# A change to a kernel

A Trainium2 kernel in raw Bass. Each change is traced through the code before it is run; then its result is given, and at the end why.

## The inputs

From the reference program:

~~~python
D_MODEL = 1024
BATCH = 1
SEQ = 256
DEPTH = 1
RET_HEADS = 4
RET_HEAD_DIM = D_MODEL // 2 // RET_HEADS
RET_WIDTH = RET_HEADS * RET_HEAD_DIM
RET_CHUNK = 128
DN_HEADS = 4
DN_HEAD_DIM = D_MODEL // 2 // DN_HEADS
DN_WIDTH = DN_HEADS * DN_HEAD_DIM
DN_CHUNK = 64
CONV_WIDTH = 4
ROPE_THETA = 10000.0
N_GROUPS = 4
EXPERTS_PER_GROUP = 8
N_EXPERTS = N_GROUPS * EXPERTS_PER_GROUP
TOP_K = 2
D_EXPERT = D_MODEL // 2
N_MOD = 6
NORM_EPS = 1e-6
IN_COLS = 4 * RET_WIDTH + 4 * DN_WIDTH + 2 * DN_HEADS
N_MIXERS = 4
EPS = 1e-6
POOL_WINDOWS = (2, 4, 8, 16)
POOL_GROUP = D_MODEL // len(POOL_WINDOWS)
S5_GROUP = 16
S5_GROUPS = D_MODEL // S5_GROUP
S5_STATE = 64
S5_DT_MIN = 1e-3
S5_DT_MAX = 1e-1
LRU_WIDTH = D_MODEL
LRU_BLOCKS = 4
LRU_BLOCK = LRU_WIDTH // LRU_BLOCKS
LRU_CONV = 4
LRU_C = 8.0
SB_HEADS = 16
SB_HEAD_DIM = D_MODEL // SB_HEADS
SB_Q_BLOCK = 128
FFN_HIDDEN = 2816
FFN_CONV = 3
_drawn_inputs = setup_inputs
def setup_inputs(seed=0):
    out = dict(first_inputs(seed))
    for name, value in second_inputs(seed + 1).items():
        if name != "x":
            out[name + "_2"] = value
    return out
def setup_inputs(seed=0):
    import zlib
    import numpy as np
    out = dict(_drawn_inputs(seed))
    spreads = {}
    factors = {'norm1_w': 3.449,
     'dn_norm_w': 4.595,
     'norm2_w': 3.37,
     'b_group': 23.52,
     'b_expert': 4.678,
     'final_norm_w': 102.77,
     'norm_mix_g_2': 74.585,
     'norm_ffn_g_2': 17.694,
     'pool_b_2': 123.33,
     'ffn_conv_b_2': 34.54}
    for name, (base, spread) in spreads.items():
        noise = np.random.default_rng([zlib.crc32(name.encode()), seed]).standard_normal(out[name].shape)
        drawn = base * np.exp(spread * noise) if base else spread * noise
        out[name] = __import__('jax').numpy.asarray(drawn.astype(out[name].dtype))
    for name, factor in factors.items():
        out[name] = (out[name] * factor).astype(out[name].dtype)
    return out
~~~

## The kernel

This version passes the check below. Parts that the changes do not touch are left out, as marked.

~~~python
from contextlib import ExitStack
import numpy as np
import concourse.bass as bass
from concourse import mybir
ALU = mybir.AluOpType
ACT = mybir.ActivationFunctionType
AX = mybir.AxisListType.X
F32 = mybir.dt.float32
F32R = mybir.dt.float32r
I32 = mybir.dt.int32
# ... lines 11 to 16 stand in the diff
MIDDLE = NE // 2
SMALL_LOADS = 12 * 16
WINDOWS = (2, 4, 8, 16)
SECOND = 1
FIRST = (0, 2)
class Tally:
    def __init__(self, sem):
        self.sem, self.n, self.at = sem, 0, {}
    def up(self, *name):
        self.n += 1
        if name:
            self.at[name] = self.n
        return self.sem, 1
    def now(self):
        return self.sem, self.n
    def of(self, *name):
        return self.sem, self.at[name]
class Banks:
    def __init__(self):
        self.turn, self.count, self.kept, self.at = 0, [0] * 8, set(), {}
# ... lines 37 to 41 left out
    def take(self, name, keep):
        while self.turn % 8 in self.kept:
            self.turn += 1
        b = self.turn % 8
        self.turn += 1
        self.count[b] += 1
        self.at[name] = (b, self.count[b])
        if keep:
            self.kept.add(b)
        return b, self.count[b]
class Slots:
    def __init__(self):
        self.count, self.at, self.before, self.inside = {}, {}, {}, {}
    def place(self, name, s, transfers=1):
        self.count[s] = self.count.get(s, 0) + transfers
        self.before[name] = self.inside.get(s)
        self.inside[s] = name
        self.at[name] = (s, self.count[s])
class Route:
    def __init__(self, sem, p, jobs, done, bank_free, banks):
        self.p, self.jobs = p, jobs
        self.mm = done
        self.high_rows, self.low_rows, self.spread_ready = (sem(p + n) for n in ("high_rows", "low_rows", "spread_ready"))
        self.picked, self.silu_done = sem(p + "picked"), sem(p + "silu_done")
        self.bank_free, self.banks = bank_free, banks
    def drained(self, *name):
        b, k = self.banks.at[name]
        return self.bank_free[b], k
# ... lines 70 to 73 left out
def constants():
    p = np.arange(128)
    out = {}
    out["ident"] = np.eye(128)
    out["sel"] = np.repeat((p[:, None] % 32 == 0) * 1.0, 128, axis=1)
    out["nhalf"] = np.full((128, 1), -0.5)
# ... lines 80 to 92 stand in the diff
    for h in range(4):
# ... lines 94 to 106 stand in the diff
    t = np.arange(256)[None, :]
    parts = []
    for w in WINDOWS:
        count = np.minimum(t + 1, w)
        band = np.where((t - s >= 0) & (t - s < w), 1.0 / count, 0.0) - (t == s)
        u = t[:, 128:]
        own = np.where((u - (s + 128) >= 0) & (u - (s + 128) < w), 1.0 / w, 0.0) - (u == s + 128)
        parts += [band, own]
    return np.ascontiguousarray(np.concatenate(parts, axis=1), np.float32)
def layout():
    at, out = 0, {}
# ... lines 118 to 121 left out
def program(nc, I, out):
    where, n_const = layout()
    ctx = ExitStack()
    with ctx:
        def sb(name, shape, dt=F32):
            return ctx.enter_context(nc.sbuf_tensor(name, shape, dt))
        def sem(name):
            return ctx.enter_context(nc.semaphore(name))
        C = sb("consts", [128, 258])
# ... lines 131 to 143 left out
        S = sb("S", [128, 3322])
# ... lines 145 to 148 left out
        def sa(name, shape):
            return room_a.enter_context(nc.sbuf_tensor(name, shape, F32))
        arena = sa("arena", [128, 3, 4096])
        proj = sa("proj", [128, 5, 2, 512])
        with ExitStack() as room_q:
            RQ = room_q.enter_context(nc.sbuf_tensor("RQ", [128, 8, 256], F32))
        RQr = room_a.enter_context(nc.sbuf_tensor("RQ_r", [128, 8, 256], F32R))
# ... lines 156 to 162 stand in the diff
        room_a.close()
        AH, AL = (sb(k, [128, 22, 256], F32R) for k in ("act_h", "act_l"))
        WH, WL = (sb(k, [128, 2, 2048], F32R) for k in ("w_h", "w_l"))
        HH, HL = (sb(k, [128, 8, 256], F32R) for k in ("h_h", "h_l"))
        held = nc.dram_tensor("held", (128, 1024), F32, kind="Internal").ap()
        held_r = nc.dram_tensor("held_r", (128, 1280), F32, kind="Internal").ap()
        PS = [ctx.enter_context(nc.psum_tensor(f"ps{i}", [128, 512], F32)) for i in range(8)]
        def cst(name):
            a, n = where[name]
            return C[:, a:a + n] if a < 258 else CB[:, a - 258:a - 258 + n]
# ... lines 173 to 190 left out
        def mid(ap, n=2):
            return ap.unsqueeze(1).to_broadcast([128, n, ap.shape[1]])
        def v4(ps):
            return ps[:, :].rearrange("p (h i) -> p h i", h=4)
# ... lines 195 to 199 left out
            return ap.to_broadcast([128, *shape])
        def tok(n):
# ... lines 202 to 217 stand in the diff
        VBT = qkv[:, 8:12, :].rearrange("p a b -> p (a b)").rearrange(by_heads, n=2, h=4)
        SQ = MX[:, :, :].rearrange("p n (a t) -> p (n a) t", t=256)
# ... lines 220 to 223 left out
        first_at = where["incl"][0] - 258
        w2_first = [CB[:, first_at:first_at + 1024], CB[:, first_at + 1024:first_at + 2048], gates[:, 1, :],
# ... lines 226 to 279 left out
        rows = hT[:, 5, :]
# ... lines 281 to 298 left out
        sv, both = small(2), small(4).rearrange("p (n q) -> p n q", n=2)
# ... lines 300 to 309 left out
        mm, vd, ad, gd = (Tally(sem(n)) for n in ("matmuls_done", "vector_done", "scalar_done", "gpsimd_done"))
        bank_free = [sem(f"bank_free{b}") for b in range(8)]
        banks = Banks()
        slots = [ring[:, i, :] for i in range(R)] + [arena[:, i, :] for i in range(3)]
        slot_full = [sem(f"slot_full{s}") for s in range(R + 3)]
        half_full = [sem(f"half_full{s}") for s in range(R + 3)]
# ... lines 316 to 326 left out
        def part_views(s):
            kind, i, half = parts[s]
# ... lines 329 to 342 left out
        first_a, first_b, second_in = sem("first_down_a"), sem("first_down_b"), sem("second_down")
# ... lines 344 to 352 left out
        def drained(*name):
            b, k = banks.at[name]
            return bank_free[b], k
        (const_in, stacks_in, mods_in, consts2_in, x_in, early_in, small_in, gains_in,
         stored) = (sem(n) for n in ("const_in", "stacks_in", "mods_in", "consts2_in", "x_in", "early_in", "small_in",
                                     "gains_in", "stored"))
        ada_half = sem("ada_half")
        crep_ready, rows_ready, qk_ready, vn_ready, dn_rows, x1_ready = (
            sem(n) for n in ("crep_ready", "rows_ready", "qk_ready", "vn_ready", "dn_rows", "x1_ready"))
        chosen, places_ready, ffn_rows, split_ready, act_ready = (
            sem(n) for n in ("chosen", "places_ready", "ffn_rows", "split_ready", "act_ready"))
        silu_c, qkv_act, qk_squared, softplus_step, qk_exp, exp_decay, head_sq = (
            sem(n) for n in ("silu_c", "qkv_act", "qk_squared", "softplus_step", "qk_exp", "exp_decay", "head_sq"))
        gate_exp, second_sq, mix_rows, w_high, tap_ready, act_high = (
            sem(n) for n in ("gate_exp", "second_sq", "mix_rows", "w_high", "tap_ready", "act_high"))
        pow_ready, gate_rows, decay_ready, masked_ready, rotated, ret_rows, z_weighted, angles = (
# ... lines 369 to 374 stand in the diff
        split_high, split_low, rows_high, rows_low, mixed_high, gate2_in = (
            sem(n) for n in ("split_high", "split_low", "rows_high", "rows_low", "mixed_high", "gate2_in"))
        first_sq, third_sq, weighted_half, pool_scaled = (sem(n) for n in ("first_sq", "third_sq", "weighted_half", "pool_scaled"))
        main = Route(sem, "", [(e, 0) for e in range(NE)], mm, bank_free, banks)
        more = Route(sem, "more_", [(e, blk) for e in range(NE) for blk in range(1, NBLK)],
                     Tally(sem("more_matmuls_done")), [sem(f"more_bank_free{b}") for b in range(8)], Banks())
        more_full, more_used = [sem(f"more_full{i}") for i in range(3)], {}
        more_vd = Tally(sem("more_vector_done"))
        spilled, restored = sem("spilled"), sem("restored")
        more_places_ready, more_shares_ready = sem("more_places_ready"), sem("more_shares_ready")
        def tensor_program(pe):
            def take(*name, keep=False):
                b, k = banks.take(name, keep)
                if k > 1:
                    pe.wait_ge(bank_free[b], k - 1)
                return PS[b]
            def turn_over(n):
                b = banks.next()
                if banks.count[b]:
                    pe.wait_ge(bank_free[b], banks.count[b])
                for _ in range(n):
                    pe.matmul(PS[b][:, 0:256], ident, C[:, 0:256], start=True, stop=True)
            def four(name, lhs, rhs, keep=False):
                ps = take(*name, keep=keep)
# ... lines 399 to 404 stand in the diff
                    i = pe.transpose(ps[:, h * 128:(h + 1) * 128], src(h), ident)
                i.then_inc(*mm.up(*name))
            def four_chunks(ps, s, n, kind, first=False, final=False):
                half = parts[s][2]
                _, high, low = part_views(s)
                w = (low if kind == 1 else high).rearrange("p (k c) -> p k c", k=4)
                for k in range(4):
                    rows_k = hTr[:, 4 * half + k, tok(n)] if kind == 2 else row_high[half][:, k, tok(n)]
# ... lines 413 to 448 left out
            pe.transpose(ps[:, 0:56], stacks[0:56, 0, :], ident[0:56, 0:56]).then_inc(*mm.up("cols"))
# ... lines 450 to 501 left out
            pe.wait_ge(consts2_in, 16)
            for n in range(2):
                i = pe.matmul(ps[:, 8 * n:8 * n + 8], ab_turned[:, tok(n)], cst("ab_sum"), start=True, stop=True)
            i.then_inc(*mm.up("ab_sum"))
# ... lines 506 to 576 left out
            def queries(n):
                if n == 0:
                    pe.wait_ge(qk_ready, 2)
                four(("att", n), lambda h: qkv[:, 4 + h, tok(n)], lambda h: qkv[:, h, tok(n)])
            for n in range(2):
                four(("bt", n), lambda h: BR[:, n, h, :], lambda h: ident)
            pe.wait_ge(qk_ready, 1)
            for n in range(2):
# ... lines 585 to 601 stand in the diff
                    ada(7)
                elif level == 2:
                    project(3)
                elif level == 3:
                    project(5)
                elif level == 4:
# ... lines 608 to 610 left out
                elif level == 6:
                    project(6)
                for n in range(2):
# ... lines 614 to 622 stand in the diff
                    project(4)
                    ada(4)
                elif level == 3:
                    ada(5)
                elif level == 4:
                    turn_rotated(1)
                    ada(6)
                elif level == 5:
# ... lines 631 to 637 left out
            pe.wait_ge(*drained("xt", 6, 0))
            pe.wait_ge(*drained("xt", 6, 1))
# ... lines 640 to 747 left out
            def places():
# ... lines 749 to 817 left out
        def tensor_experts(pe, E, acc, low, high, aside, before_first, behind_first):
            end = NE if E is main else high
            def take(*name, keep=False):
                b, k = E.banks.take(name, keep)
                if k > 1:
                    pe.wait_ge(E.bank_free[b], k - 1)
                return PS[b]
# ... lines 825 to 836 left out
            def up(i):
                u1, half1, full1 = expert_weights(E, "w1", i)
                u3, half3, full3 = expert_weights(E, "w3", i)
                ps = take("up", i)
                for k in range(8):
                    if k % 4 == 0:
                        pe.wait_ge(*E.drained("pick", i // 2, k // 4))
                        pe.wait_ge(*(half1 if k == 0 else full1))
                    pe.matmul(ps[0:SLOTS, :], XTe[i % 2][:, k, :], u1[:, k, :], start=(k == 0), stop=(k == 7))
                    if k % 4 == 0:
                        pe.wait_ge(*(half3 if k == 0 else full3))
                    t = pe.matmul(ps[64:64 + SLOTS, :], XTe[i % 2][:, k, :], u3[:, k, :], start=(k == 0), stop=(k == 7))
                    if k == 3:
                        t.then_inc(*E.mm.up("up_half", i))
                t.then_inc(*E.mm.up("up", i))
# ... lines 852 to 882 left out
            def combine_last(i):
                pe.wait_ge(*E.drained("down", i))
                for n in range(2):
                    for j in range(2):
                        own = slice(64 * j, 64 * j + 64)
# ... lines 888 to 915 left out
        def tensor_last(pe, take, turn_over):
# ... lines 917 to 992 left out
            for h in range(22, 33):
                wh = WH[:, h % 2, :].rearrange("p (c n) -> p c n", c=2)
                wl = WL[:, h % 2, :].rearrange("p (c n) -> p c n", c=2)
                turns = [(k, a) for k in range(2) for a in range(4)]
# ... lines 997 to 1008 left out
        def vector_program(ve):
            pow_at = [0]
            def full(*name):
                ve.wait_ge(*mm.of(*name))
                return PS[banks.at[name][0]]
            def free(*name):
                return bank_free[banks.at[name][0]], 1
# ... lines 1016 to 1029 left out
            def lower(s):
                src, high, low = part_views(s)
                ve.wait_ge(split_high, s + 1)
                ve.tensor_tensor(low, src, high.bitcast(F32), ALU.subtract).then_inc(split_low, 1)
# ... lines 1034 to 1081 left out
            ve.tensor_copy(ab, full("ab_sum")[:, 0:16].rearrange("p (n h) -> p n h", n=2)).then_inc(*free("ab_sum"))
            ve.wait_ge(*drained("ab_sum"))
            ve.wait_ge(early_in, 48)
            ve.tensor_tensor(z, ab[:, :, 0:4], mid(dtb), ALU.add).then_inc(*vd.up("z"))
# ... lines 1086 to 1094 left out
            ve.scalar_tensor_tensor(gl, z, -1.0, mid(eal), ALU.mult, ALU.mult).then_inc(*vd.up())
# ... lines 1096 to 1108 left out
            ve.wait_ge(exp_decay, 1)
            ve.tensor_tensor(BE, EG, beta, ALU.mult).then_inc(*vd.up())
            for n in range(2):
# ... lines 1112 to 1114 left out
                for h in range(4):
                    i = ve.tensor_scalar(DEC[:, n, h, :], ps[:, h * 128:(h + 1) * 128], GC[:, n, h:h + 1], 0.0,
                                         ALU.subtract, ALU.min)
                i.then_inc(*free("dec", n))
# ... lines 1119 to 1130 stand in the diff
                    ve.wait_ge(*mm.of("rq", 1, 1))
                ve.tensor_tensor(WT[:, h, 0:256], ps[:, 0:256], dec_r[:, h, :], ALU.mult)
                ve.tensor_tensor(WT[:, h, 256:384], ps[:, 256:384], dec_r[:, h, 0:128],
# ... lines 1134 to 1139 stand in the diff
                ve.tensor_reduce(ss[:, 4 * n + 4:4 * n + 8], junk, AX, ALU.add).then_inc(*vd.up("head_sum", turn))
            def head_scale(turn, n, o):
                r4 = rr[:, 4 * n + 4:4 * n + 8]
# ... lines 1143 to 1153 stand in the diff
            queries(0)
            lower(2)
            for level in range(1, 7):
                if level == 1:
# ... lines 1158 to 1172 stand in the diff
                    lower(5)
                elif level == 3:
                    gate_total(4)
                    gate_total(5)
                elif level == 5:
# ... lines 1178 to 1184 left out
            ve.tensor_tensor(UK, v4(ps), DEC[:, 0, :, 127:128].to_broadcast([128, 4, 128]), ALU.mult).then_inc(*free("u0"))
            head_sums(1, 0, mixed(0, 0))
            head_scale(1, 0, OR[0])
            ve.tensor_copy(ST, v4(full("st"))).then_inc(*free("st"))
            lower(8)
            ve.tensor_tensor(VN, v4(full("vn")), heads_bc(BE[:, 1, :]), ALU.mult).then_inc(*free("vn"))
            ve.wait_ge(*drained("vn"))
            ve.tensor_tensor(VN, VBT[:, 1], VN, ALU.subtract).then_inc(vn_ready, 1)
# ... lines 1193 to 1195 left out
            ve.tensor_copy(U1, v4(full("u1"))).then_inc(*free("u1"))
            ve.wait_ge(ret_rows, 2)
            ve.tensor_tensor(OR[1], v4(full("oq")), heads_bc(EG[:, 1, :]), ALU.mult).then_inc(*free("oq"))
# ... lines 1199 to 1201 left out
            ve.tensor_tensor(OR[1], OR[1], v4(ps), ALU.add).then_inc(*free("o1"))
            column_total(4)
            def mixed_low(n, g):
                ps = full("m_turned", n, g)
                ve.wait_ge(mixed_high, 2 * g + n + 1)
                ve.tensor_tensor(hTr[:, 4 * g:4 * g + 4, tok(n)], ps[:, :].rearrange("p (c t) -> p c t", c=4),
                                 row_high[g][:, :, tok(n)].bitcast(F32), ALU.subtract).then_inc(*free("m_turned", n, g))
# ... lines 1209 to 1274 left out
            ve.tensor_tensor(sc_g, sc_g, mid(cst("rev4")), ALU.mult).then_inc(*vd.up())
# ... lines 1276 to 1314 left out
            def places():
# ... lines 1316 to 1318 left out
                    ve.tensor_scalar(Q[i], cst("places"), slot[:, k, n:n + 1], cst("ids")[:, i:i + 1], ALU.is_equal,
                                     ALU.mult).then_inc(places_ready, 1)
# ... lines 1321 to 1323 left out
                ve.tensor_scalar(of_block(row_of, 0), ps[:, 0:NE], SPARE, None, ALU.add).then_inc(*free("places", 0))
# ... lines 1325 to 1331 left out
                    ve.tensor_scalar(Q[i], cst("places"), slot[:, k, n:n + 1], gate[:, k, n:n + 1], ALU.is_equal,
                                     ALU.mult).then_inc(shares_ready, 1)
# ... lines 1334 to 1343 left out
                    ve.tensor_scalar(Q[i], cst("places"), slot[:, k, n:n + 1], cst("ids")[:, i:i + 1], ALU.is_equal,
                                     ALU.mult).then_inc(more_places_ready, 1)
# ... lines 1346 to 1350 left out
                    ve.tensor_scalar(Q[i], cst("places"), slot[:, k, n:n + 1], gate[:, k, n:n + 1], ALU.is_equal,
                                     ALU.mult).then_inc(more_shares_ready, 1)
# ... lines 1353 to 1411 left out
        def vector_experts(ve, E, end, aside, places, gate_values, behind_first, middle):
            def full(*name):
                ve.wait_ge(*E.mm.of(*name))
                return PS[E.banks.at[name][0]]
            def free(*name):
                return E.bank_free[E.banks.at[name][0]], 1
            def up(i):
                ps = full("up", i)
                ve.wait_ge(E.silu_done, i + 1)
                if i > 1:
                    ve.wait_ge(*E.mm.of("turn_h", i - 2))
                ve.tensor_tensor(HD[i % 2], SL[i % 2], ps[64:64 + SLOTS, :], ALU.mult).then_inc(*free("up", i))
# ... lines 1424 to 1438 left out
            def low_part(i):
                for j in range(2):
                    own, other = slice(64 * j, 64 * j + 64), slice(64 - 64 * j, 128 - 64 * j)
# ... lines 1442 to 1592 left out
        def scalar_program(ac):
            def full(*name):
                ac.wait_ge(*mm.of(*name))
                return PS[banks.at[name][0]]
            def free(*name):
                return bank_free[banks.at[name][0]], 1
# ... lines 1599 to 1612 left out
            def ada(j):
# ... lines 1614 to 1625 left out
                else:
                    ac.copy(dst, ps[:, :]).then_inc(*free("ada", j))
# ... lines 1628 to 1634 left out
            for g in range(2):
                for n in range(2):
                    ac.wait_ge(*drained("x_turned", n, g))
                ac.copy(row_high[g], hT[:, 4 * g:4 * g + 4, :]).then_inc(rows_high, 1)
            def higher(s):
                kind, i, _ = parts[s]
                src, high, _ = part_views(s)
                ac.wait_ge(*filled((kind, i)))
                if s > 1:
                    ac.wait_ge(*mm.of("part", s - 2))
                ac.copy(high, src).then_inc(split_high, 1)
# ... lines 1646 to 1656 left out
            ac.wait_ge(*drained("ab_sum"))
# ... lines 1658 to 1675 left out
            ac.activation(EG, GC, ACT.Exp).then_inc(exp_decay, 1)
            higher(1)
            for n in range(2):
                ac.wait_ge(*drained("dec", n))
                ac.activation(DEC[:, n], DEC[:, n], ACT.Exp).then_inc(exp_decay, 1)
# ... lines 1681 to 1689 left out
            def turn_rotated(seg):
                for n in range(2):
                    ps = full("rq", seg, n)
                    ac.copy(RQ[:, 4 * seg:4 * seg + 4, tok(n)], v4(ps)).then_inc(*free("rq", seg, n))
            def head_squares(junk, o):
                ac.activation(junk, o, ACT.Square).then_inc(head_sq, 1)
            def retained(n):
# ... lines 1697 to 1699 left out
                ac.copy(OR[n], v4(ps)).then_inc(*free("ret", n))
# ... lines 1701 to 1708 left out
            ac.copy(KT, v4(full("kt"))).then_inc(*free("kt"))
            for level in range(1, 7):
                for n in range(2):
# ... lines 1712 to 1718 stand in the diff
                    higher(4)
                    project(0, 0)
# ... lines 1721 to 1723 left out
                elif level == 3:
# ... lines 1725 to 1740 left out
            def turn_mixed(n, g):
                ps = full("m_turned", n, g)
                ac.copy(row_high[g][:, :, tok(n)], ps[:, :].rearrange("p (c t) -> p c t", c=4)).then_inc(mixed_high, 1)
# ... lines 1744 to 1753 left out
            ac.copy(OR[0], v4(full("o0"))).then_inc(*free("o0"))
# ... lines 1755 to 1765 left out
            def turned(n):
                ps = full("x1_turned", n, 0)
                ac.copy(hT[:, 0:4, tok(n)], ps[:, :].rearrange("p (c t) -> p c t", c=4)).then_inc(*free("x1_turned", n, 0))
# ... lines 1769 to 1788 left out
            def aside(i):
# ... lines 1790 to 1794 left out
                if i == FIRST_GAIN - 2:
                    ac.wait_ge(gains_in, 64)
                    ac.wait_ge(gains_zeroed, 2)
                    ac.copy(gain_parts[0:4, :], gain_in).then_inc(gains_high, 1)
                q = i - FIRST_GAIN
                if 0 <= q < 8:
                    row = GAINS[q // 2][1]
                    ac.copy(row[:, col_range(q % 2)], full("gain", q)[:, :]).then_inc(*free("gain", q))
# ... lines 1803 to 1821 left out
        def scalar_experts(ac, E, end, aside, middle):
            def up(i):
                ac.wait_ge(*E.mm.of("up", i))
                ps = PS[E.banks.at["up", i][0]]
                if i > 1:
                    ac.wait_ge(*E.drained("up", i - 2))
                ac.activation(SL[i % 2], ps[0:SLOTS, :], ACT.Silu).then_inc(E.silu_done, 1)
            def high(i):
# ... lines 1830 to 1832 left out
                for j in range(2):
                    own = slice(64 * j, 64 * j + 64)
# ... lines 1835 to 1852 left out
        def scalar_last(ac, full, free, row_squares):
# ... lines 1854 to 1863 left out
            def mix(n):
                ac.wait_ge(*vd.of("norms", n))
                ac.wait_ge(second_sq, n + 1)
                ac.activation(MX[:, n, :], V[n], ACT.Copy, scale=both[:, n, 1:2]).then_inc(mix_rows, 1)
            def high(h):
# ... lines 1869 to 1873 left out
                ac.copy(dst, src).then_inc(w_high, 1)
# ... lines 1875 to 1889 left out
            for n in range(2):
                for g in range(2):
                    ps = full("f_turned", n, g)
                    ac.copy(HH[:, 4 * g:4 * g + 4, tok(n)], ps[:, :].rearrange("p (c t) -> p c t", c=4)).then_inc(act_high, 1)
# ... lines 1894 to 1905 left out
            def act_top(h):
                ac.wait_ge(gated, h + 1)
                ac.copy(AH[:, h, :], TH[:, 2 * (h % 4), :]).then_inc(act_high, 1)
# ... lines 1909 to 1926 left out
        def gpsimd_program(po):
            def power(scale, eps_val, src, tmp):
                m, y, _ = tmp
                po.tensor_scalar(m, src, scale, eps_val, ALU.mult, ALU.add).then_inc(*gd.up())
                po.wait_ge(*gd.now())
# ... lines 1932 to 1934 left out
                power(1.0 / 1024, 1e-6, ss[:, n:n + 1], [q[:, 0:1] for q in tms[n]])
            def head_power(turn, n):
# ... lines 1937 to 1942 stand in the diff
                row_power("x_sq", n, n=n)
            po.wait_ge(*vd.of("gates"))
# ... lines 1945 to 1947 left out
            po.wait_ge(*mm.of("dn", 2, 3))
            for g in range(2):
# ... lines 1950 to 1964 stand in the diff
            def rotate(seg, n):
                pv = proj[:, seg, n, :].rearrange("p (h a f) -> p h a f", h=4, a=2)
                x1, x2 = pv[:, :, 0, :], pv[:, :, 1, :]
                cb, sb_ = mid(cs[:, n, :], 4), mid(sn[:, n, :], 4)
# ... lines 1969 to 1973 left out
                for q, (xa, tr) in enumerate(((x1, cb), (x2, sb_), (x2, cb), (x1, sb_))):
                    po.tensor_tensor(rt[q], xa, tr, ALU.mult).then_inc(*gd.up())
                po.wait_ge(*gd.now())
                po.tensor_tensor(x1, rt[0], rt[1], ALU.subtract)
# ... lines 1978 to 1983 left out
            def weight_z(n):
                po.wait_ge(*drained("proj", 4, n))
# ... lines 1986 to 1991 stand in the diff
            PI = 3.1415925
            po.wait_ge(small_in, SMALL_LOADS)
            po.tensor_copy(posf, posi[:, :]).then_inc(*gd.up())
            po.wait_ge(consts2_in, 16)
            po.wait_ge(*gd.now())
            for n in range(2):
                po.tensor_scalar(ang[:, n, :], cst("freq"), posf[:, n:n + 1], None, ALU.mult).then_inc(*gd.up())
            po.wait_ge(*gd.now())
            po.tensor_scalar(kk_, ang, float(1 / (2 * np.pi)), None, ALU.mult).then_inc(*gd.up())
            po.wait_ge(*gd.now())
            po.tensor_scalar(kk_, kk_, MAGIC, None, ALU.add).then_inc(*gd.up())
            po.wait_ge(*gd.now())
            po.tensor_scalar(kk_, kk_, -MAGIC, None, ALU.add).then_inc(*gd.up())
            for cc in (C1, C2, C3):
                po.wait_ge(*gd.now())
                po.tensor_scalar(cs, kk_, -cc, None, ALU.mult).then_inc(*gd.up())
                po.wait_ge(*gd.now())
                po.tensor_tensor(ang, ang, cs, ALU.add).then_inc(*gd.up())
            po.wait_ge(*gd.now())
            po.tensor_scalar(ang, ang, PI, -PI, ALU.min, ALU.max).then_inc(angles, 1)
# ... lines 2012 to 2018 stand in the diff
                    rotate(0, 1)
                elif level == 3:
# ... lines 2021 to 2031 left out
            for j in range(4):
                po.tensor_scalar(rows[:, 64 * j:64 * j + 64], cst("places")[:, 0:64], 64.0 * j, None, ALU.add).then_inc(rows_made, 1)
# ... lines 2034 to 2037 left out
            po.tensor_tensor(gain_sel, ident[64:128, 64:68].unsqueeze(2).to_broadcast([64, 4, 128]),
                             ident[64:128, 96:100].unsqueeze(2).to_broadcast([64, 4, 128]), ALU.add).then_inc(gains_zeroed, 1)
# ... lines 2040 to 2054 left out
        def sync_program(sp):
            def used(name):
                if name == ("high",):
                    return mm.of("wo", 1, 1)
                kind, i = name
# ... lines 2060 to 2068 left out
            def used_half(name):
                kind = name[0]
# ... lines 2071 to 2099 left out
            load_in("dn", 2, 3072)
            sp.wait_ge(ab_zeroed, 1)
# ... lines 2102 to 2108 stand in the diff
            small_load(gates[:, 0, :], I["b_ada"][0, 2048:3072].partition_broadcast(128))
            small_load(WR[:, :, 0:4], I["w_group"][0].rearrange("(p c) n -> p c n", c=8))
            small_load(WR[:, :, 4:36], I["w_expert"][0].rearrange("(p c) n -> p c n", c=8))
            small_load(rb[:, 0:4], I["b_group"][0, :].partition_broadcast(128))
            small_load(rb[:, 4:36], I["b_expert"][0, :].partition_broadcast(128))
            cw2 = I["ffn_conv_w_2"].rearrange("l k (m p) -> (l k m) p", p=128)
            small_load(stacks[0:96, 1, :], cw2[0:96, :])
            small_load(stacks[0:36, 2, :], cw2[96:132, :])
            small_load(stacks[36:80, 2, :], I["ffn_conv_b_2"].rearrange("l (m p) -> (l m) p", p=128))
# ... lines 2118 to 2132 left out
            for i in range(2):
                sp.dma_start(bias2[64 * i:64 * i + 64, :],
                             I["b_ada"][0, 5120 + 512 * i:5632 + 512 * i].partition_broadcast(64)).then_inc(gate2_in, 16)
            load_ada(11)
# ... lines 2137 to 2143 stand in the diff
            def expert(kind, e):
                w, c = chunks[kind]
                return w[e].rearrange("(p c) n -> p c n", c=c)
# ... lines 2147 to 2182 left out
            sp.dma_start(CB[:, first_at:first_at + 2048].rearrange("p (a b) -> p a b", b=1024), w2_src[:, 0:2, :]).then_inc(first_a, 16)
# ... lines 2184 to 2191 left out
            with sp.If(some > 0):
# ... lines 2193 to 2205 left out
                def load_more(s, i):
                    kind = ("w1", "w3", "w2")[s]
                    src = expert(kind, more.jobs[i][0])
                    if i:
                        sp.wait_ge(*more.mm.of("down" if kind == "w2" else "up", i - 1))
# ... lines 2211 to 2230 left out
            sp.dma_start(slots[s][:, 0:1536], I["late"]).then_inc(slot_full[s], 16)
            sp.dma_start(slots[s][:, 2048:4096].rearrange("p (a b) -> p a b", b=256),
                         I["pool_w_2"][0].rearrange("g (c p) d -> p (g c) d", p=128)).then_inc(slot_full[s], 16)
# ... lines 2234 to 2301 left out
~~~

## The check

Each version is built for the chip and then run in the instruction-level simulator with its race detector on. The run must end, and the outputs must be finite and agree with the reference within bounds. A version can fail by a data race, a semaphore race, a deadlock, NaN or inf, wrong values, a read of memory that it has not written, or a refusal by the build. The simulator fills memory that was never written with NaN and refuses most reads of bytes that still belong to an earlier tile.

## Change 1, to the kernel above

~~~diff
--- before.py
+++ after.py
@@ -11,6 +11,7 @@
 U32 = mybir.dt.uint32
 R = 4
 SLOTS = 64
+HALF = 64
 NBLK = 256 // SLOTS
 NE = 32
 SPARE = 9999.0
@@ -80,13 +81,21 @@
     out["eps"] = np.full((128, 1), 1e-6)
     out["strict"] = (p[:, None] < p[None, :]) * 1.0
     out["ones"] = np.ones((128, 128))
+    freq = np.float32(10000.0) ** (-np.arange(0, 128, 2, dtype=np.float32) / np.float32(128))
+    out["freq"] = np.tile(freq[None], (128, 1))
+    out["rev4"] = np.tile(np.arange(4, 0, -1)[None], (128, 1))
+    out["rev8"] = np.tile(np.arange(8, 0, -1)[None], (128, 1))
+    out["places"] = np.tile((np.arange(128) % SLOTS)[None], (128, 1))
+    out["ids"] = np.stack([p, p + 128, p, p + 128], axis=1) - SPARE
+    out["ab_sum"] = (p[:, None] % 32 == np.arange(8)[None, :]) * 1.0
     out["incl"] = (p[:, None] <= p[None, :]) * 1.0
-    masks = []
-    for level in range(7):
+    masks, q, own = [], p[:, None] % HALF, np.arange(HALF)[None, :]
+    for level in range(6):
         b = 1 << level
-        same = (p[:, None] // (2 * b)) == (p[None, :] // (2 * b))
-        masks.append(same & ((p[:, None] // b) % 2 == 0) & ((p[None, :] // b) % 2 == 1))
+        same = (q // (2 * b)) == (own // (2 * b))
+        masks.append(same & ((q // b) % 2 == 0) & ((own // b) % 2 == 1))
     out["masks"] = np.concatenate(masks, axis=1) * 1.0
+    out["ident_half"] = (q == own) * 1.0
     i = np.arange(256)
     rel = (i[None, :] - p[:, None]).astype(np.float64)
     dec = []
@@ -94,13 +103,6 @@
         lg = np.log1p(-(2.0 ** (-5.0 - h)))
         dec.append(np.where(rel >= 0, np.exp(lg * np.maximum(rel, 0)), 0.0) * 128.0 ** -0.5)
     out["decay"] = np.concatenate(dec, axis=1)
-    freq = np.float32(10000.0) ** (-np.arange(0, 128, 2, dtype=np.float32) / np.float32(128))
-    out["freq"] = np.tile(freq[None], (128, 1))
-    out["rev4"] = np.tile(np.arange(4, 0, -1)[None], (128, 1))
-    out["rev8"] = np.tile(np.arange(8, 0, -1)[None], (128, 1))
-    out["places"] = np.tile((np.arange(128) % SLOTS)[None], (128, 1))
-    out["ids"] = np.stack([p, p + 128, p, p + 128], axis=1) - SPARE
-    out["ab_sum"] = (p[:, None] % 32 == np.arange(8)[None, :]) * 1.0
     return {k: np.ascontiguousarray(v, np.float32) for k, v in out.items()}
 def late_constants():
     s = np.arange(128)[:, None]
@@ -156,7 +158,7 @@
         with ExitStack() as room_h:
             hT = room_h.enter_context(nc.sbuf_tensor("hT", [128, 8, 256], F32))
         hTr = room_a.enter_context(nc.sbuf_tensor("hT_r", [128, 8, 256], F32R))
-        CB = sa("consts2", [128, n_const - 258])
+        CB = sa("consts2", [128, where["incl"][0] - 258 + 2048])
         part_ = sa("part", [128, 2, 512])
         stacks = sa("stacks", [128, 3, 128])
         WR = sa("WR", [128, 8, 36])
@@ -202,16 +204,20 @@
             return slice(n * 128, (n + 1) * 128)
         ident, incl, strict, ones = cst("ident"), cst("incl"), cst("strict"), cst("ones")
         eps, sel, half = cst("eps"), cst("sel"), cst("nhalf")
-        masks = cst("masks").rearrange("p (l i) -> p l i", l=7)
+        masks = cst("masks").rearrange("p (l i) -> p l i", l=6)
         dec_r = cst("decay").rearrange("p (h i) -> p h i", h=4)
         pool_ = arena[:, :, :].rearrange("p a b -> p (a b)")
         D9 = [pool_[:, 1024 * i:1024 * i + 1024].rearrange("p (n h i) -> p n h i", n=2, h=4) for i in range(9)]
-        DEC, BT, ATT, AT, PM = D9[0:5]
-        LT, XM, XT = D9[5:7], D9[7], D9[8]
+        DEC, BT, ATT, XT = D9[0], D9[1], D9[2], D9[8]
+        def half_blocks(i):
+            return pool_[:, 512 * i:512 * i + 512].rearrange("p (n h i) -> p n h i", n=2, h=4)
+        AT, ATL, PM, XM, XTD = half_blocks(6), half_blocks(7), half_blocks(8), half_blocks(14), half_blocks(15)
+        LT = [half_blocks(10), half_blocks(11)]
+        TOP, LOW = slice(0, HALF), slice(HALF, 128)
         qkv = pool_[:, 9216:12288].rearrange("p (m t) -> p m t", m=12)
-        U0, UK = PM[:, 0], PM[:, 1]
+        U0, UK = D9[4][:, 0], D9[4][:, 1]
         U1 = UK
-        ST, VN = LT[0][:, 0], LT[0][:, 1]
+        ST, VN = D9[5][:, 0], D9[5][:, 1]
         by_heads = "p (n h i) -> p n h i"
         GR = RQ[:, 0:4, :].rearrange("p a b -> p (a b)").rearrange(by_heads, n=2, h=4)
         BR = RQ[:, 4:8, :].rearrange("p a b -> p (a b)").rearrange(by_heads, n=2, h=4)
@@ -369,6 +375,7 @@
             sem(n) for n in ("pow_ready", "gate_rows", "decay_ready", "masked_ready", "rotated", "ret_rows",
                              "z_weighted", "angles"))
         ab_zeroed, chunk_ready_a, chunk_ready_v = sem("ab_zeroed"), sem("chunk_ready_a"), sem("chunk_ready_v")
+        diagonal_ready = sem("diagonal_ready")
         rows_made, gated, router_scaled, h2_rows = (sem(n) for n in ("rows_made", "gated", "router_scaled", "h2_rows"))
         gains_zeroed, gains_high, gains_low = (sem(n) for n in ("gains_zeroed", "gains_high", "gains_low"))
         overflow_known, shares_ready = sem("overflow_known"), sem("shares_ready")
@@ -399,6 +406,14 @@
                 for h in range(4):
                     i = pe.matmul(ps[:, h * 128:(h + 1) * 128], lhs(h), rhs(h), start=True, stop=True)
                 i.then_inc(*mm.up(*name))
+            def half_pairs(kind, level, lhs, rhs, both=True):
+                ps = [take(kind, level, n) for n in range(2)]
+                turns = [(0, TOP), (1, LOW), (1, TOP), (0, LOW)] if both else [(1, TOP), (0, TOP)]
+                for h in range(4):
+                    for n, rows in turns:
+                        i = pe.matmul(ps[n][rows, HALF * h:HALF * h + HALF], lhs(rows, n, h), rhs(rows, n, h), start=True, stop=True)
+                        if h == 3 and (n, rows) in turns[-2:]:
+                            i.then_inc(*mm.up(kind, level, n))
             def four_turned(name, src, keep=False):
                 ps = take(*name, keep=keep)
                 for h in range(4):
@@ -585,17 +600,26 @@
                 four(("at", n), lambda h: qkv[:, 4 + h, tok(n)], lambda h: qkv[:, 4 + h, tok(n)])
             project(0)
             project(1)
-            for n in range(2):
-                pe.wait_ge(masked_ready, n + 1)
-                four(("l0", n), lambda h: LT[0][:, n, h, :], lambda h: ident)
+            pe.wait_ge(masked_ready, 2)
+            half_pairs("xm", 0, lambda rows, n, h: LT[0][rows, n, h, :], lambda rows, n, h: ident[rows, rows])
             keys_by_token()
             queries(0)
             for level in range(1, 7):
                 L2 = LT[level % 2]
                 for n in range(2):
-                    pe.wait_ge(masked_ready, 2 * level + n + 1)
-                    pe.wait_ge(*(drained("l0", n) if level == 1 else drained("xm", level - 1, n)))
-                    four(("pm", level, n), lambda h: L2[:, n, h, :], lambda h: XM[:, n, h, :])
+                    if level < 6:
+                        pe.wait_ge(masked_ready, 2 * level + n + 1)
+                    else:
+                        pe.wait_ge(*drained("at", n))
+                    pe.wait_ge(*drained("xm", level - 1, n))
+                if level < 6:
+                    half_pairs("pm", level, lambda rows, n, h: L2[rows, n, h, :], lambda rows, n, h: XM[rows, n, h, :])
+                else:
+                    for n in range(2):
+                        ps = take("pm", 6, n)
+                        for h in range(4):
+                            i = pe.matmul(ps[LOW, HALF * h:HALF * h + HALF], ATL[TOP, n, h, :], XM[TOP, n, h, :], start=True, stop=True)
+                        i.then_inc(*mm.up("pm", 6, n))
                 if level == 1:
                     queries(1)
                 elif level == 5:
@@ -614,9 +638,15 @@
                     pe.wait_ge(*drained("pm", level, n))
                     if level > 1:
                         pe.wait_ge(*drained("xt", level - 1, n))
-                    four(("xt", level, n), lambda h: PM[:, n, h, :], lambda h: XT[:, n, h, :])
-                    if level < 6:
-                        four(("xm", level, n), lambda h: XT[:, n, h, :], lambda h: PM[:, n, h, :])
+                if level < 6:
+                    half_pairs("xm", level, lambda rows, n, h: XTD[rows, n, h, :], lambda rows, n, h: PM[rows, n, h, :], both=level < 5)
+                    half_pairs("xt", level, lambda rows, n, h: PM[rows, n, h, :], lambda rows, n, h: XTD[rows, n, h, :])
+                else:
+                    for n in range(2):
+                        ps = take("xt", 6, n)
+                        for h in range(4):
+                            i = pe.matmul(ps[TOP, HALF * h:HALF * h + HALF], PM[LOW, n, h, :], XT[LOW, n, h, LOW], start=True, stop=True)
+                        i.then_inc(*mm.up("xt", 6, n))
                 if level == 1:
                     project(2)
                 elif level == 2:
@@ -1119,12 +1149,16 @@
             lower(1)
             for n in range(2):
                 ps = full("bt", n)
-                ve.wait_ge(decay_ready, n + 1)
+                ve.wait_ge(exp_decay, n + 2)
                 ve.tensor_tensor(BT[:, n], v4(ps), DEC[:, n], ALU.mult).then_inc(*free("bt", n))
             for n in range(2):
                 ps = full("at", n)
                 ve.wait_ge(*drained("bt", n))
-                ve.tensor_tensor(AT[:, n], v4(ps), BT[:, n], ALU.mult).then_inc(*free("at", n))
+                for rows in (TOP, LOW):
+                    ve.tensor_tensor(AT[rows, n], v4(ps)[rows, :, rows], BT[rows, n, :, rows], ALU.mult).then_inc(diagonal_ready, 1)
+            for n in range(2):
+                ve.tensor_tensor(ATL[TOP, n], v4(PS[banks.at["at", n][0]])[TOP, :, LOW], BT[TOP, n, :, LOW],
+                                 ALU.mult).then_inc(*free("at", n))
             def scores(h):
                 ps = full("scores", h)
                 if h == 0:
@@ -1134,6 +1168,7 @@
                                  ALU.mult).then_inc(*free("scores", h))
             def queries(n):
                 ps = full("att", n)
+                ve.wait_ge(decay_ready, n + 1)
                 ve.tensor_tensor(ATT[:, n], v4(ps), DEC[:, n], ALU.mult).then_inc(*free("att", n))
             def head_sums(turn, n, junk):
                 ve.wait_ge(head_sq, turn)
@@ -1143,11 +1178,13 @@
                 newton(r4, [q[:, 4:8] for q in tms[n]])
                 ve.wait_ge(*vd.now())
                 ve.tensor_tensor(o, o, heads_bc(r4), ALU.mult).then_inc(*vd.up("head_scaled", turn))
-            idb = mid(ident, 4)
+            def halves(ps):
+                return ps[:, 0:4 * HALF].rearrange("p (h i) -> p h i", h=4)
+            idb = mid(cst("ident_half"), 4)
             for n in range(2):
                 ve.wait_ge(masked_ready, n + 1)
-                ve.tensor_tensor(XT[:, n], idb, LT[0][:, n], ALU.subtract)
-                ve.tensor_tensor(XM[:, n], idb, v4(full("l0", n)), ALU.subtract).then_inc(*free("l0", n))
+                ve.tensor_tensor(XTD[:, n], idb, LT[0][:, n], ALU.subtract)
+                ve.tensor_tensor(XM[:, n], idb, halves(full("xm", 0, n)), ALU.subtract).then_inc(*free("xm", 0, n))
             full("vb", 1)
             for n in range(2):
                 ve.tensor_tensor(VBT[:, n], v4(full("vb", n)), heads_bc(beta[:, n, :]), ALU.mult).then_inc(*free("vb", n))
@@ -1158,15 +1195,22 @@
                     queries(1)
                 elif level == 2:
                     lower(4)
+                if level < 6:
+                    for n in range(2):
+                        ps, rows = halves(full("xm", level, n)), slice(0, 128) if level < 5 else TOP
+                        ve.wait_ge(*drained("xm", level - 1, n))
+                        ve.tensor_tensor(XM[rows, n], XM[rows, n], ps[rows], ALU.subtract).then_inc(*free("xm", level, n))
                 for n in range(2):
-                    if level < 6:
-                        ps = full("xm", level, n)
-                        ve.wait_ge(*(drained("l0", n) if level == 1 else drained("xm", level - 1, n)))
-                        ve.tensor_tensor(XM[:, n], XM[:, n], v4(ps), ALU.subtract).then_inc(*free("xm", level, n))
-                    ps = full("xt", level, n)
+                    ps = halves(full("xt", level, n))
                     if level > 1:
                         ve.wait_ge(*drained("xt", level - 1, n))
-                    ve.tensor_tensor(XT[:, n], XT[:, n], v4(ps), ALU.subtract).then_inc(*free("xt", level, n))
+                    if level < 5:
+                        ve.tensor_tensor(XTD[:, n], XTD[:, n], ps, ALU.subtract).then_inc(*free("xt", level, n))
+                    elif level == 5:
+                        ve.tensor_tensor(XT[TOP, n, :, TOP], XTD[TOP, n], ps[TOP], ALU.subtract)
+                        ve.tensor_tensor(XT[LOW, n, :, LOW], XTD[LOW, n], ps[LOW], ALU.subtract).then_inc(*free("xt", 5, n))
+                    else:
+                        ve.tensor_scalar(XT[TOP, n, :, LOW], ps[TOP], -1.0, None, ALU.mult).then_inc(*free("xt", 6, n))
                 if level == 1:
                     lower(3)
                 elif level == 2:
@@ -1712,7 +1756,8 @@
                     ps = full("pm", level, n)
                     if level > 1:
                         ac.wait_ge(*drained("xt", level - 1, n))
-                    ac.copy(PM[:, n], v4(ps)).then_inc(*free("pm", level, n))
+                    rows = slice(0, 128) if level < 6 else LOW
+                    ac.copy(PM[rows, n], ps[rows, 0:4 * HALF].rearrange("p (h i) -> p h i", h=4)).then_inc(*free("pm", level, n))
                 if level == 1:
                     rope_tables()
                 elif level == 2:
@@ -1937,6 +1982,8 @@
                 po.wait_ge(*vd.of("head_sum", turn))
                 power(1.0 / 128, 1e-6, ss[:, 4 * n + 4:4 * n + 8], [q[:, 4:8] for q in tms[n]])
             po.memset(AB, 0.0).then_inc(ab_zeroed, 1)
+            po.wait_ge(ab_zeroed, 1)
+            po.memset(XT[LOW, :, :, TOP], 0.0).then_inc(*gd.up())
             po.wait_ge(const_in, 16)
             po.tensor_tensor(both_halves, ident[:, 0:36], ident[:, 64:100], ALU.add).then_inc(*gd.up())
             for n in range(2):
@@ -1950,15 +1997,12 @@
                 po.wait_ge(rows_high, g + 1)
                 po.tensor_tensor(hTr[:, 4 * g:4 * g + 4, :], hT[:, 4 * g:4 * g + 4, :], row_high[g].bitcast(F32),
                                  ALU.subtract).then_inc(rows_low, 1)
-            for n in range(2):
-                po.wait_ge(exp_decay, n + 2)
-                po.tensor_tensor(DEC[:, n], DEC[:, n], mid(incl, 4), ALU.mult).then_inc(decay_ready, 1)
             def masked(level):
                 for n in range(2):
                     if level == 0:
-                        po.wait_ge(*drained("at", n))
+                        po.wait_ge(diagonal_ready, 2 * n + 2)
                     elif level == 2:
-                        po.wait_ge(*drained("l0", n))
+                        po.wait_ge(*drained("xm", 0, n))
                     elif level > 2:
                         po.wait_ge(*mm.of("pm", level - 2, n))
                     po.tensor_tensor(LT[level % 2][:, n], AT[:, n], mid(masks[:, level, :], 4), ALU.mult).then_inc(masked_ready, 1)
@@ -1986,6 +2030,8 @@
                 po.tensor_tensor(segment(4, n), segment(4, n), mid(dnw, 4), ALU.mult).then_inc(z_weighted, 1)
             masked(0)
             masked(1)
+            for n in range(2):
+                po.tensor_tensor(DEC[:, n], DEC[:, n], mid(incl, 4), ALU.mult).then_inc(decay_ready, 1)
             MAGIC = 12582912.0
             C1, C2 = 6.28125, 0.0019350051879882812
             C3 = float(2 * np.pi - C1 - C2)
@@ -2012,7 +2058,7 @@
             po.wait_ge(*ad.of("abs"))
             po.tensor_scalar(cs, cs, -1.0, float(np.pi / 2), ALU.mult, ALU.add).then_inc(angles, 1)
             for level in range(1, 7):
-                if level < 6:
+                if level < 5:
                     masked(level + 1)
                 if level == 2:
                     rotate(0, 0)
@@ -2102,7 +2148,7 @@
             sp.dma_start(AB[:, :, 0:8], w_in[:, :, 4096:4104]).then_inc(early_in, 16)
             sp.dma_start(alog, I["a_log"][0, :].partition_broadcast(128)).then_inc(early_in, 16)
             sp.dma_start(dtb, I["dt_bias"][0, :].partition_broadcast(128)).then_inc(early_in, 16)
-            sp.dma_start(CB[:, :], I["consts"][:, 258:n_const]).then_inc(consts2_in, 16)
+            sp.dma_start(CB[:, 0:n_const - 258], I["consts"][:, 258:n_const]).then_inc(consts2_in, 16)
             small_load(dnw, I["dn_norm_w"][0, :].partition_broadcast(128))
             sp.dma_start(posi[:, :], I["positions"].rearrange("b (n p) -> p (b n)", p=128),
                          allow_slow_non_contiguous=True).then_inc(small_in, 16)
@@ -2137,7 +2183,8 @@
             load(("wo", 0), w_out[:, :, 0:512])
             load(("wo", 1), w_out[:, :, 512:1024])
             w2_src = I["w2"][0][0].rearrange("(p c) n -> p c n", c=4)
-            sp.wait_ge(masked_ready, 14)
+            sp.wait_ge(masked_ready, 12)
+            sp.wait_ge(decay_ready, 2)
             sp.wait_ge(*drained("scores", 3))
             sp.dma_start(CB[:, first_at:first_at + 2048].rearrange("p (a b) -> p a b", b=1024), w2_src[:, 0:2, :]).then_inc(first_a, 16)
             chunks = {"w1": (I["w1"][0], 8), "w3": (I["w3"][0], 8), "w2": (I["w2"][0], 4)}
~~~

### Trace

1. Hunks in order.
- `HALF = 64`; small constants move ahead of `incl`; `masks` becomes 6 levels of [128, 64]; new `ident_half`.
- `CB` is resized to `where["incl"][0] - 258 + 2048`; its load covers `0:n_const - 258`.
- AT, ATL, PM, XM, XTD, LT become [128, 2, 4, 64] views of `pool_`; XT stays `D9[8]`; U0/UK, ST/VN keep `D9[4]`, `D9[5]`.
- New semaphore `diagonal_ready`; new `half_pairs`, two banks a call; "l0" becomes ("xm", 0).
- TensorE: "pm", "xm", "xt" as 64×64 matmuls; level 6 written out.
- VectorE: BT waits on `exp_decay` instead of `decay_ready`; AT and ATL are split; `queries` gains the `decay_ready` wait; XTD/XM/XT updates.
- ScalarE: PM copy narrowed.
- GpSimd: memset of `XT[LOW, :, :, TOP]`; the `DEC *= incl` block moves behind `masked(1)`; `masked(6)` goes.
- Sync: `masked_ready` 14 → 12, plus `decay_ready` 2.

2. Constants. Offsets: ident 0, sel 128, nhalf 256, eps 257, strict 258, ones 386, freq 514, rev4 578, rev8 582, places 590, ids 718, ab_sum 722, incl 730, masks 858, ident_half 1242, decay 1306, `n_const` 2330. `first_at` = 472; CB has 2520 columns and the load fills 2072. The w2 load over CB[472:2520] covers incl, masks, ident_half and decay. Readers: masks (12 = levels 0–5 × 2 increments), incl (`decay_ready` 2), decay (`drained("scores", 3)`), ident_half (VectorE at level 0; `masked(2)` waits on `drained("xm", 0, n)`, which precedes count 12). All four are covered. The old CB was 2594 − 258 = 2336 columns, so growth is 184 floats, 736 bytes a partition; the total cannot be formed.

3. Aliases in `pool_`, in floats: AT 3072, ATL 3584, PM 4096, LT 5120 and 5632, XM 7168, XTD 7680, XT 8192–9216, qkv from 9216. No two overlap. UK (4608) now overlaps none of these; U0 overlaps PM and ST/VN overlap LT, behind waits that are left out.

4. The memset. XT is arena slot 2, floats 0–1024. Does a load land there afterwards? The printed `load_in("dn", 2, 3072)` carries an offset argument of 3072, and GpSimd's `po.wait_ge(*mm.of("dn", 2, 3))`, which waits for the dn matmuls, stands later in its queue than the memset. Which slot and columns `load_in` fills is left out, so neither overlap nor safety is shown. `slots` does include all three arena rows. The memset has only `po.wait_ge(ab_zeroed, 1)` ahead of it. This stays open. Its readers are ordered through GpSimd's later `gd.now()` waits and `masked_ready`.

5. The moved DEC block. It loses `po.wait_ge(exp_decay, n + 2)`. It writes DEC, which ScalarE's Exp wrote and `BT[:, n] = ps * DEC[:, n]` reads. Chain: VectorE waits on `exp_decay` n+2, computes BT, waits `drained("bt", n)`, writes AT, increments `diagonal_ready`; `masked(0)` waits for 2 and 4 before the block. Both BT instructions have completed, so the write is ordered. `queries(n)` waits on `decay_ready` n+1 before its read.

6. Values without `incl` on BT. DEC is exp(min(·, 0)), finite. The lower triangle of AT is now nonzero, but each mask selects row block even and column block odd within a pair, strictly upper. ATL is the TOP×LOW block, wholly upper. Any other use of BT is left out.

7. `half_pairs` bank pattern. Turns per h: (bank0, TOP), (bank1, LOW), (bank1, TOP), (bank0, LOW). Row tile and column tile both follow `rows`. The Trainium skill, "PSUM — Partial Sum Buffer", states that two row tiles writing one bank × quadrant collide, while its measurements of different quadrants of one bank run clean for engine pairs. Here in each bank TOP rows write quadrants 0–1 only and LOW rows quadrants 2–3 only, so no bank × quadrant has two row tiles within a call. The same page quotes AWS as forbidding different row tiles one bank at once; (bank1, LOW) followed by (bank1, TOP) is adjacent without a wait. A bank-level conflict is possible there. Every matmul has `start=True, stop=True`, so cleared bits lose nothing.

8. Completion signals. At h = 3 the last two turns are (1, TOP) and (0, LOW), the last writes to each bank; with `both=False` both turns signal. The Trainium skill, "TensorE: Matmul & The Clock Gate", states that matmuls finish in program order, so each increment covers its bank.

9. Level 6. "pm": `ATL[TOP]` and `XM[TOP]` start at partition 0, output LOW, giving A12ᵀ·XM11. ScalarE copies only `PM[LOW]`. "xt": `PM[LOW]` and `XT[LOW, n, h, LOW]` start at 64, output TOP: PMᵀ·XT22 = XT11·A12·XT22, negated into `XT[TOP, n, :, LOW]`, the block inverse of I + A. ATL is covered by `drained("at", n)`, XM[TOP] by `drained("xm", 5, n)`, XT diagonal by `drained("xt", 5, n)`, whose increment sits on the second of two VectorE writes in a strict FIFO queue. Only written PSUM partitions are read at levels 5 and 6.

10. VectorE operand partitions. AT: PSUM `[rows]`, BT `[rows]`, output `[rows]` match. ATL: all TOP. `idb` and LT start at 0. Shapes are [·, 4, 64] throughout; `ident[rows, rows]` starts on the partition of its `lhs`.

11. ATL reads the "at" bank after the diagonal reads, same engine, and frees it last. `full("at", n)` was waited in the preceding loop; `drained("bt", n)` too.

12. XTD hazards. XTD[:, n] is written before the XM write that frees ("xm", 0, n); TensorE waits for that before "pm" level 1. At level L, VectorE's XTD update follows `full("xt", L, n)`. TensorE issues "xm" before "xt", so all readers of XTD are complete by program order. The XM update follows "xm" L, issued after "pm" L, the reader of XM. VectorE's own read of XTD at level 1 follows `full("xt", 1, n)`, downstream of the drain.

13. PM overwrite. ScalarE at level L waits `drained("xt", L-1, n)`; "xm" L−1 matmuls precede "xt" L−1, so both readers are done. LT reuse: `masked(2)` waits `drained("xm", 0, n)`, `masked(3..5)` wait on ("pm", level − 2, n).

14. Deadlock. `half_pairs` takes two banks before issuing, and "xm" plus "xt" take four per level, as many as the old loop. ("xm", 0) waits `masked_ready` 2, which needs `diagonal_ready` 4, which needs only "at" matmuls. `decay_ready` follows `masked(1)` and needs `consts2_in`-free waits only; "pm" level 1 needs `masked_ready` 4, issued before it. VectorE's order xm, xm, xt, xt matches TensorE's. With kept banks left out, a wrap onto an undrained bank cannot be counted; the take order per level changed from xt0, xm0, xt1, xm1, with freeing in the same order as taking, which forms no cycle.

15. Weighing. No printed line shows a certain fault. Two possibilities remain: the early memset against arena loads (step 4, deciding lines left out) and a bank-level row-tile conflict (step 7, closed by disjoint quadrants). The riskiest new access on printed lines is the DEC rewrite, closed by `po.wait_ge(diagonal_ready, 2 * n + 2)`. The forecast is a pass, with a data race as the likeliest alternative.

Verdict before the run: it passes the check (chance of passing: 57 in 100).

### Result

The version failed with a data race.

~~~text
RaceCondition: Serialization hazard (Pool instruction with Q7 core 0 writing SBUF partitions 64-79 then Pool instruction with Q7 core 4 writing SBUF partitions 64-79): the earlier instruction is Pool instruction #6 and engine Pool is only synchronized with Pool instructions through #5 when the current instruction issues; two Q7 cores both reading, or both writing, the same 16 SBUF partitions at the same time can corrupt data and hang the Pool engine (seen on trn2 hardware). Make the Pool engine wait for the earlier instruction's completion before it issues the current one.
Earlier instruction:
I-18328 :  PL Memset wait:S[ab_zeroed]>=1 out=[dt.float32@arena_set+794624:[[12288, 64], [128, 8], [1, 64]]] mode=Const constant=0  update:S[gpsimd_done]++1
Current instruction:
I-18330 :  PL TensorTensor wait:S[const_in]>=16 out=[dt.float32@S_set+36:[[3322, 128], [1, 36]]] in=[dt.float32@consts_set:[[258, 128], [1, 36]], dt.float32@consts_set+64:[[258, 128], [1, 36]]] op=AluOpType.add  update:S[gpsimd_done]++1
~~~

## Trying a fix

The earlier instruction is the change's `po.memset(XT[LOW, :, :, TOP], 0.0)`: `LOW` starts at partition 64 and covers 64 partitions. Cores are counted from the start partition, so core 0 writes 64-79. The current instruction, the sum into `both_halves`, starts at partition 0 over 128 partitions, so core 4 writes 64-79. Between them stands only `po.wait_ge(const_in, 16)`, which counts the constants' DMA and not the memset. Pool therefore knows completion through #5, while the memset is #6. The wait on `ab_zeroed` guards the same change of cores before the memset, but nothing guards the change back. The repair makes Pool wait for the memset's own `gpsimd_done` increment before the sum. Directly after the memset, `gd.now()` names exactly that count; no other printed hunk adds a Pool instruction starting at partition 64.

~~~diff
--- before.py
+++ after.py
@@ -1985,4 +1985,5 @@
             po.wait_ge(ab_zeroed, 1)
             po.memset(XT[LOW, :, :, TOP], 0.0).then_inc(*gd.up())
+            po.wait_ge(*gd.now())
             po.wait_ge(const_in, 16)
             po.tensor_tensor(both_halves, ident[:, 0:36], ident[:, 64:100], ALU.add).then_inc(*gd.up())
~~~

The new wait counts the memset itself, so instruction #6 has completed before the sum moves partitions 64-79 to core 4. It only waits on an increment already issued, so it adds no cycle, and no space changes. The first message may have hidden another fault: a load into the third arena row around the memset, whose lines are left out, or the 64-row matmuls sharing a bank. Those risks keep the chance moderate, with a pass more likely. Chance of passing: 70 in 100.

The patched version passed the check.

The patched version passed, which confirms that the missing wait was the fault; it was not run on a chip. The patch cures it and gives up only the overlap of the memset with `both_halves`, the hazard itself. That `ab_zeroed` guards "the same change of cores" is a guess, since the shape of `AB` is left out. The suspected arena load and shared banks raised no report. No other printed line needs mending.

## Why change 1 failed

The deciding rule comes from the message and holds even where the bytes differ, as in `arena` and `S`: two Q7 cores must not both write, or both read, the same 16 partitions at once. The Trainium skill, "GPSIMD Engine Reference", agrees that consecutive Pool instructions are no barrier between cores. Before the change, `both_halves` followed the `AB` memset with only the `const_in` wait between them, and that version passed.

The trace in hindsight. Step 4 visited the memset but looked only at what stood ahead of it, at later loads and at later readers: "The memset has only `po.wait_ge(ab_zeroed, 1)` ahead of it." No step examined the following GpSimd instruction.

The printed code held the signs. The memset covers `LOW` only, while `both_halves` is computed from `ident[:, 0:36]` on all partitions. The diff puts a same-engine wait before the memset and none after it. Step 15 instead named the DEC rewrite as the riskiest new access on printed lines and forecast a pass. Its sentence "No printed line shows a certain fault." is false, since the memset, the sum and the lack of a wait on the memset between them are all printed.

Step 2 also miscounts: "The old CB was 2594 − 258 = 2336 columns". The old constants total 2778, so CB was 2520 columns before and after, with no growth. Step 14 says that `diagonal_ready` 4 "needs only "at" matmuls"; the AT products also wait on `drained("bt", n)`, and the BT products on `exp_decay`, as step 5 says. The same step's claim that `decay_ready` needs "`consts2_in`-free waits only" fails with it: TensorE waits on `consts2_in` before the "ab_sum" matmuls, and VectorE waits for those matmuls before it frees the "dec" banks that the DEC exponentials wait on. The patched version shows no deadlock from either.

To carry over. When a change adds or moves a GpSimd compute instruction, compare the start partitions of its operands with those of the GpSimd instructions before and after it that no wait for the earlier one's completion separates from it. Where the starts put different cores on the same 16 partitions and both instructions write there, or both read there, GpSimd must wait for the completion of the earlier one before it issues the later one, even if the tensors differ.
